# A change to a kernel

A Trainium2 kernel in raw Bass. Each change is traced through the code before it is run; then its result is given, and at the end why.

## The inputs

From the reference program:

~~~python
D_MODEL = 1024
BATCH = 1
SEQ = 128
DEPTH = 2
DEC_BATCH = 1
DEC_SEQ = 1024
PAST_LEN = 128
GRID_W = 64
Q_BLOCK = 128
ROPE_BASE = 10000.0
EPS = 1e-6
N_MIXERS = 4
GROUP_W = D_MODEL // N_MIXERS
D_MIX = N_MIXERS * GROUP_W
MLA_HEADS = 4
MLA_NOPE = 64
MLA_ROPE = 32
MLA_V = GROUP_W // MLA_HEADS
MLA_Q_RANK = D_MODEL // 4
MLA_KV_RANK = D_MODEL // 8
GQA_HEADS = 4
GQA_KV_HEADS = 2
GQA_HD = GROUP_W // GQA_HEADS
DIFF_HEADS = 4
DIFF_VD = GROUP_W // DIFF_HEADS
DIFF_HD = DIFF_VD // 2
HY_W = GROUP_W
HY_ORDER = 2
HY_CONV = 3
HY_EMB = 33
HY_BANDS = (HY_EMB - 1) // 2
HY_FFN = 64
HY_DECAY_MIN = 3.07
HY_DECAY_MAX = 15.35
SPLIT_SIZES = (MLA_Q_RANK, MLA_KV_RANK, MLA_ROPE, GROUP_W,
               GQA_HEADS * GQA_HD, GQA_KV_HEADS * GQA_HD, GQA_KV_HEADS * GQA_HD, GROUP_W,
               DIFF_HEADS * 2 * DIFF_HD, DIFF_HEADS * 2 * DIFF_HD, DIFF_HEADS * DIFF_VD, GROUP_W,
               3 * HY_W, GROUP_W)
P_IN = sum(SPLIT_SIZES)
~~~

The reference program's inputs, by name, type and shape:

~~~text
x_prompt: float32 [1, 128, 1024]
x_sample: float32 [1, 1024, 1024]
cache_mla_ckv: float32 [1, 2, 128, 128]
cache_mla_krope: float32 [1, 2, 128, 32]
cache_gqa_k: float32 [1, 2, 128, 2, 64]
cache_gqa_v: float32 [1, 2, 128, 2, 64]
cache_diff_k: float32 [1, 2, 128, 4, 64]
cache_diff_v: float32 [1, 2, 128, 4, 64]
c: float32 [1, 1024]
c_ctx: float32 [1024]
norm_pre: float32 [2, 1024]
norm_post: float32 [2, 1024]
ada_w: float32 [2, 1024, 3072]
ada_b: float32 [2, 3072]
w_in: float32 [2, 1024, 3488]
w_out: float32 [2, 1024, 1024]
mla_q_norm: float32 [2, 256]
mla_wq_b: float32 [2, 256, 384]
mla_kv_norm: float32 [2, 128]
mla_wkv_b: float32 [2, 128, 512]
gqa_q_norm: float32 [2, 64]
gqa_k_norm: float32 [2, 64]
diff_lq1: float32 [2, 32]
diff_lk1: float32 [2, 32]
diff_lq2: float32 [2, 32]
diff_lk2: float32 [2, 32]
diff_subln: float32 [2, 64]
hy_conv_w: float32 [2, 3, 768]
hy_conv_b: float32 [2, 768]
hy_fw1: float32 [2, 33, 64]
hy_fb1: float32 [2, 64]
hy_fw2: float32 [2, 64, 64]
hy_fb2: float32 [2, 64]
hy_fw3: float32 [2, 64, 1024]
hy_freq: float32 [2, 2, 64]
hy_decay: float32 [2, 256]
hy_bias: float32 [2, 2, 256]
~~~

## The kernel

This version passes the check below. Parts that the changes do not touch are left out, as marked.

~~~python
import math
from contextlib import ExitStack
import concourse.bass as bass
import numpy as np
from concourse import mybir
F32 = mybir.dt.float32
F32R = mybir.dt.float32r
ACT = mybir.ActivationFunctionType
ALU = mybir.AluOpType
AX = mybir.AxisListType
P = 128
D = 1024
KD = D // P
DEPTH = 2
NT = 8
TT = NT + 1
TOK = TT * P
CACHE, PROMPT = NT, NT + 1
# ... lines 19 to 22 left out
WC = 512
CHUNKS = {"hy0": (2464, 512), "hy1": (2976, 512), "mla": (0, 416), "mla_gate": (416, 256),
          "gqa": (672, 512), "gqa_gate": (1184, 256), "diff": (1440, 512), "diff_vg": (1952, 512)}
STREAM = [("ada", j) for j in range(6)] + [(c, 0) for c in CHUNKS] + [("out", 0), ("out", 1)]
SLOT = {c: n % 2 for n, c in enumerate(STREAM)}
# ... lines 28 to 32 left out
PARTS = ((0, 512), (512, 512), (1024, 128))
# ... lines 34 to 40 left out
HT = 0
W0 = HT + KD * TOK
OT = W0 + 2 * KD * WC
# ... lines 44 to 48 left out
TF = FREE
TI = TF + 4096
# ... lines 51 to 68 left out
KA = QA + 4 * TOK
# ... lines 70 to 72 left out
SLOTS = {"mla": PT, "gqa": KB, "diff0": KB, "diff1": KB}
PROB = {"mla": PT + 4 * 1152, "gqa": KB + 8 * 1152, "diff0": PT, "diff1": PT}
DD = PT + 6 * 1152
DQ, LAMQ, LAMP = DD + 512, OT + 4 * TOK + 1600, OT + 4 * TOK + 1728
OE = PT + 7 * 1152
ATT_END = OE + GW
QB_MLA = OT + 2 * TOK
TH = {"mla": GATE_T, "gqa": PT + 5504, "diff": KB + 4 * 1152}
ZB = PT
WQB = ZB + 2 * WC
# ... lines 83 to 88 left out
SPLIT = ZB + 2 * WC
ROPE_GQA = OT + 4 * TOK
# ... lines 91 to 93 left out
CKEY = {"gqa": GAINS + 384, "diff0": CKEY_DIFF, "diff1": CKEY_DIFF}
ROT = CKEY_DIFF + 128
SQ = ROT + 768
XN = (TI, TI + D, TI + 2 * D, TI + 3 * D, A_DEC, A_DEC + D)
RING = len(XN)
XR, GR, YN = B2, B2 + 3 * D, B2 + 5 * D
NARENA = max(ATT_END, HY_END + GW)
PAIRS = {"mla": ((0, 1), (2, 3)), "gqa": ((0, 1), (2, 3)), "diff0": ((0, 1),), "diff1": ((0, 1),)}
DK = {"mla": 96, "gqa": 64, "diff0": 32, "diff1": 32}
OUT_TILE = {"mla": 0, "gqa": 2, "diff0": 4, "diff1": 5, "hy": 6}
MAPS = {"mla": 1, "gqa": 1, "diff0": 2, "diff1": 2}
NSLOT = {"mla": 4, "gqa": 8, "diff0": 4, "diff1": 4}
QUERY_TILES = {1: [(0, 1), (2, 3), (4, 5), (6, 7), (NT,)], 2: [(t,) for t in range(TT)]}
BLOCKS = {g: [(tiles, p) for tiles in QUERY_TILES[MAPS[g]] for p in range(len(PAIRS[g]))] for g in PAIRS}
# ... lines 108 to 113 stand in the diff
SPLIT_W = {"gqa": 896, "diff0": 768, "diff1": 768}
N_CONST = 6
BARRIERS = 5
AHEAD = {"mla": 1, "gqa": 2, "diff0": 3, "diff1": 3}
def last_unit(grp, n):
    return max(u for u, x in enumerate(UNITS[grp]) if x[0] == n)
def first_unit(grp, n):
    return min(u for u, x in enumerate(UNITS[grp]) if x[0] == n)
# ... lines 122 to 126 left out
    return sum(pieces(grp, x) for x in range(u)) + j
# ... lines 128 to 133 left out
def late(grp, g):
    return bool(due(grp, g))
# ... lines 136 to 139 left out
def slot(grp, u):
    n, i, ti = UNITS[grp][u]
    if MAPS[grp] == 2:
        return 2 * (n % 2) + i
# ... lines 144 to 149 stand in the diff
    return ((PROMPT * P, P),) if t == NT else KEY_CHUNKS
def key_tile(t):
# ... lines 152 to 169 left out
    def up(self, name, key=None, n=1):
        s = self.raw(name)
        self.count[name] += n
        self.mark[name, self.layer, key] = self.mark[name, self.layer, "all"] = self.count[name]
        return s, n
    def now(self, name):
        return self.raw(name), self.count[name]
    def at(self, name, key=None, back=0):
        return self.raw(name), (self.known[1][name, self.layer - back, key] if self.known else 1)
    def all(self, name, back=0):
        return self.at(name, "all", back)
class Banks:
    def __init__(self, signals, known):
        self.s, self.known = signals, known
        self.filled, self.drains, self.last, self.jobs = {}, {}, {}, {}
# ... lines 185 to 207 left out
    def settled(self):
        return [(self.s.raw(f"bank{b}_drained"), v) for b, v in sorted(set(self.last.values()))]
    def found(self, job, part, back=0):
        return self.known[2][self.s.layer - back, job][part] if self.known else (0, 1, 1)[part]
# ... lines 212 to 215 left out
    def full(self, job, back=0):
        return self.s.raw(f"bank{self.bank(job, back)}_filled"), self.found(job, 1, back)
# ... lines 218 to 221 left out
def program(nc, I, outs, known=None):
    with ExitStack() as ctx:
        ctx.enter_context(nc.allow_non_contiguous_dma(reason="a few short parameter columns"))
        S = Signals(nc, ctx, known)
        K = Banks(S, known)
        def sb(name, shape):
            return ctx.enter_context(nc.sbuf_tensor(name, shape, F32))
# ... lines 229 to 231 left out
        def rounded(name, off, n):
            return nc.alloc_sbuf_tensor_at(name, [P, n], F32R, offset=arena_offset + 4 * off)
        q_parts = rounded("q_parts", QA, 4 * TOK)[:, :].rearrange("p (h n) -> p h n", h=4)
        k_parts = rounded("k_parts", KA, 4 * NKEY * P)[:, :].rearrange("p (h n) -> p h n", h=4)
# ... lines 236 to 241 stand in the diff
                return v
            g = "abcd"[:len(shape)]
            return v.rearrange(f"p ({' '.join(g)}) -> p {' '.join(g)}", **dict(zip(g, shape)))
        ident = sb("ident", [P, P])
        sel = sb("sel", [P, 2, P])
        csil = sb("csil", [P, KD, 2])
        craw = sb("craw", [P, KD, 2])
        mcol = sb("mcol", [P, 2 * KD, 2])
        gpre = sb("gpre", [P, KD])
# ... lines 251 to 264 left out
        hT = at(HT, KD, TOK)
        oT = at(OT, KD, TOK)
        W = at(W0, 2, KD, WC)
        xs, spectrum_kept, gates_kept = outs["xs"], outs["spectrum_kept"], outs["gates_kept"]
        def rows(t):
            return slice(t, NT * P, NT) if t < NT else slice(NT * P, TOK)
# ... lines 271 to 302 left out
        def _(sp):
# ... lines 304 to 313 left out
            for l in S.layers():
# ... lines 315 to 371 left out
                sp.dma_start(gates_kept, at(SGH, 2 * D)).then_inc(*S.up("gate_rows_kept", None, 16))
# ... lines 373 to 397 left out
                sp.wait_ge(*S.at("scores", ("mla", len(UNITS["mla"]) - 1)))
# ... lines 399 to 417 left out
                for i, v in enumerate(("diff_lq1", "diff_lk1", "diff_lq2", "diff_lk2")):
# ... lines 419 to 422 left out
                for part in range(2):
                    if part == 1:
# ... lines 425 to 427 left out
                    load(at(CKEY_DIFF, P), I["cache_diff_k"][0][bass.ds(l, 1)][:, :, 2 * part:2 * part + 2, :]
                         .rearrange("o p h n -> (o p) (h n)"), f"diff{part}_cache")
                    sp.wait_ge(*S.at("state_ready", f"diff{part}"))
                    sp.dma_start(outs["new_diff_k"][0][bass.ds(l, 1)][:, :, 2 * part:2 * part + 2, :]
                                 .rearrange("o p h n -> (o p) (h n)"),
                                 at(ZB + P, P)).then_inc(*S.up("state_stored", f"diff{part}", 16))
                    if part == 0:
                        sp.wait_ge(*K.emptied(("v", "diff", NT)))
                        sp.dma_start(outs["new_diff_v"][0][bass.ds(l, 1)].rearrange("o p h n -> (o p) (h n)"),
                                     at(VV + PROMPT * GW, GW)).then_inc(*S.up("values_stored", None, 16))
                chunk()
# ... lines 439 to 444 stand in the diff
                    load(at(TF, 4096), I["tab_f"], "transform_table")
                    S.layer = l
                sp.wait_ge(*S.at("squares_summed", ("diff1", len(HEADS_NORMED) - 1)))
                load(at(GR, 2 * D), gates_kept, "gate_rows_back")
                def store_x(t):
                    sp.wait_ge(*S.at("x_updated", t))
                    sp.dma_start(xs[bass.ds(l + 1, 1)][:, rows(t), :].rearrange("o p n -> (o p) n"),
                                 at(XR + (t % 3) * D, D)).then_inc(*S.up(f"x_stored{t % 3}", t, 16))
                for t in range(TT):
# ... lines 454 to 456 left out
                    load(at(XR + (t % 3) * D, D), xs[bass.ds(l, 1)][:, rows(t), :].rearrange("o p n -> (o p) n"),
                         f"xr{t % 3}_loaded", t)
# ... lines 459 to 469 left out
        def _(pe):
# ... lines 471 to 474 left out
            def mm(out, lhsT, rhs, start=True, stop=True):
                return nc.tensor.matmul(out, lhsT, rhs, start=start, stop=stop)
            def flip(out, src):
                n = src.shape[0]
# ... lines 479 to 498 left out
            for l in S.layers():
                if l >= 1:
                    pe.wait_ge(*S.at("sine", 2, 1))
                def weights(c, j=0):
                    pe.wait_ge(*S.at(f"weights{SLOT[c, j]}_loaded", (c, j)))
# ... lines 504 to 616 left out
                def gate(grp, c, c0, f, i, banks):
                    weights(c)
                    tok, n = PARTS[i]
# ... lines 620 to 687 left out
                def out_tile(grp, t, src, banks):
# ... lines 689 to 692 left out
                    last.then_inc(*K.done(("oT", grp, t)))
# ... lines 694 to 706 left out
                def attention(grp):
                    units, steps = UNITS[grp], tail_step(grp)
# ... lines 709 to 717 left out
                    def scores(x, chunk):
                        n, i, ti = units[x]
                        tiles, p = BLOCKS[grp][n]
                        t, m = tiles[ti], PAIRS[grp][p][i]
                        qs, parts = slice(t * P, (t + 1) * P), chunks(t)
                        if x >= 2 and chunk == 0:
                            pe.wait_ge(*S.at("exps", (grp, x - 2)))
                        for j, (c, w) in enumerate(parts):
                            if j != chunk:
                                continue
                            out, ks = bank[3 * (x % 2) + j][:, 0:w], slice(c, c + w)
                            if grp == "mla":
                                mm(out, q_parts[0:96, m, qs], k_parts[0:96, m, ks], True, False)
                                mm(out, q_parts[0:96, m, qs], k_low[0:96, m, ks], False, False)
                                last = mm(out, q_low[0:96, m, qs], k_parts[0:96, m, ks], False, True)
                            else:
                                mm(out, q_parts[:, m, qs], k_parts[:, m - m % 2, ks], True, False)
                                last = mm(out, q_parts[:, m, qs], k_parts[:, m - m % 2 + 1, ks], False, True)
                            if j == len(parts) - 1:
                                last.then_inc(*S.up("scores", (grp, x)))
                    def turn(u, j):
# ... lines 739 to 744 left out
                        kts = key_tiles(grp, n)[4 * j:4 * j + 4]
# ... lines 746 to 750 left out
                    def values(n):
                        kts, u0, u1 = key_tiles(grp, n), first_unit(grp, n), last_unit(grp, n)
                        tiles, p = BLOCKS[grp][n]
                        nq = P * len(tiles)
                        for kt in kts:
                            if kt == kts[0]:
                                take_bank(7, S.at("read_out", (grp, n)))
                                for eng in ("scalar", "vector"):
                                    own = [(u, j) for u in range(u0, u1 + 1) for j in range(pieces(grp, u))
                                           if piece_engine(grp, u, j) == eng]
                                    if own:
                                        pe.wait_ge(*S.at(f"turned_{eng}", (grp, piece_number(grp, *own[-1]))))
                            for i in range(2):
                                s0 = slot(grp, u0) + 2 * i
                                prob = at(SLOTS[grp], NSLOT[grp], TT, P)[:, s0:s0 + len(tiles), kts.index(kt), :]
                                vc = 64 * PAIRS[grp][p][i] if grp == "mla" else 64 * p
                                for w in range(2):
                                    row0 = 64 * i + 32 * w
                                    last = mm(bank[7][row0:row0 + 32, 0:nq].rearrange("p (a n) -> p a n", n=P),
                                              at(VV + kt * GW + vc + 32 * w, 32), prob, kt == kts[0], kt == kts[-1])
                        last.then_inc(*S.up("values", (grp, n)))
                        spread_sums(n, u0, len(tiles))
                    def spread_sums(n, u0, nt):
                        pe.wait_ge(*S.at("inverse_sums", (grp, n)))
                        for i in range(2):
                            for ti in range(nt):
                                c = 56 + 4 * (n % 2) + nt * i + ti
                                last = mm(bank[7][64 * i:64 * i + 64, GW + ti * P:GW + (ti + 1) * P],
# ... lines 779 to 784 left out
                    for g in range(steps):
                        burst, behind = due(grp, g), late(grp, g - 1)
                        new, old, last_turn = g < len(units), 0 <= g - 2 < len(units), 0 <= g - 3 < len(units)
                        for c in (0, 1, 2):
                            if new:
                                scores(g, c)
# ... lines 791 to 794 left out
                        for n in burst:
                            values(n)
                        if old:
                            turn(g - 2, 0)
                        if old and not late(grp, g):
                            turn(g - 2, 1)
                        if g == len(units):
                            pe.wait_ge(*S.at("exps", (grp, g - 2)))
                            pe.wait_ge(*S.at("exps", (grp, g - 1)))
                        if grp == "mla" and g in (len(units), len(units) + 2):
                            weights("gqa")
                            project("gqa", "proj", (g - len(units)) // 2, "gqa", 0, 512, [(g - len(units)) // 2])
                        if grp == "gqa" and len(units) <= g < len(units) + 3:
                            weights("diff")
                            diff_project("diff0", g - len(units), [g - len(units)])
                def out_product(t, half):
                    if (t, half) == (0, 0):
                        for x in range(2):
                            pe.wait_ge(*S.at("exps", ("diff1", 2 * len(UNITS["diff1"]) - 2 + x)))
                    for b, (n0, _) in enumerate(HEADS_NORMED):
# ... lines 815 to 823 stand in the diff
                    released = {}
                    def take_bank(b, after):
                        if b in released:
                            pe.wait_ge(*released[b])
                        released[b] = after
                    def scores(u, s):
                        n, i, _ = units[u]
                        t, x = BLOCKS[grp][n][0][0], 2 * u + s
                        if x >= 2:
                            pe.wait_ge(*S.at("exps", (grp, x - 2)))
                        for j, (c, w) in enumerate(chunks(t)):
                            last = mm(bank[3 * (x % 2) + j][:, 0:w], q_parts[0:96, 2 * i + s, t * P:(t + 1) * P],
                                      k_parts[0:96, 2 * i + s, c:c + w])
                        last.then_inc(*S.up("scores", (grp, x)))
                    def turn(u, j):
                        if not (0 <= u < len(units) and j < pieces(grp, u)):
# ... lines 840 to 842 left out
                        kts = key_tiles(grp, units[u][0])[4 * j:4 * j + 4]
                        take_bank(b, S.at("turned_scalar", (grp, number)))
# ... lines 845 to 851 stand in the diff
                            pe.wait_ge(*K.emptied(("v", "diff", NT)))
                            pe.wait_ge(*K.emptied(("v", grp, 1)))
                        pe.wait_ge(*S.at("turned_scalar", (grp, piece_number(grp, 2 * n + 1, pieces(grp, 2 * n + 1) - 1))))
                        for kt in kts:
                            for i in range(2):
                                prob = at(SLOTS[grp], 4, TT, P)[:, slot(grp, 2 * n + i), kts.index(kt), :]
                                for w in range(2):
# ... lines 859 to 864 stand in the diff
                        pe.wait_ge(*S.at("head_squares", (grp, b)))
                        take_bank(7, S.at("roots_begun", (grp, b)))
                        mm(bank[7][:, 0:(n1 - n0) * P], halves[:, :], at(DQ, (n1 - n0) * P), True, False)
                        for k in range(n1 - n0):
                            last = mm(bank[7][:, k * P:(k + 1) * P], at(TH["diff"] + k * P, P), ident[:, :],
                                      False, k == n1 - n0 - 1)
                        last.then_inc(*S.up("squares_summed", (grp, b)))
# ... lines 872 to 878 stand in the diff
                        if g < len(units):
                            scores(g, 1)
# ... lines 881 to 885 left out
                        for b in normed(g - 1):
                            head_squares(b)
# ... lines 888 to 896 stand in the diff
                        if grp == "diff0" and len(units) <= g < len(units) + 3:
                            diff_project("diff1", g - len(units), [g - len(units)])
                        if grp == "diff1" and g in OUT_AHEAD:
                            out_product(*OUT_AHEAD[g])
                def mla_latent(t):
                    pe.wait_ge(*S.at("latent", t))
                    ps = claim(("cT", t), K.next())
                    if t < TT:
                        for i in range(3):
                            last = flip(ps[:, i * P:(i + 1) * P], at(ZB + (t % 2) * WC + i * P, P))
# ... lines 907 to 909 left out
                def mla_expand(t):
                    pe.wait_ge(*K.emptied(("cT", t)))
                    if t < TT:
                        ps = claim(("q", t), K.next())
                        for k in range(2):
                            last = mm(ps[:, 0:384], at(CT + k * P, P), at(WQB + k * 384, 384), k == 0, k == 1)
                        last.then_inc(*K.done(("q", t)))
                    ps = claim(("kv", t), K.next())
                    mm(ps[:, :], at(CT + 2 * P, P), at(WKVB, 512)).then_inc(*K.done(("kv", t)))
# ... lines 919 to 1011 left out
        def _(act):
            def link(ins):
                ins.then_inc(*S.up("scalar_step"))
                act.wait_ge(*S.now("scalar_step"))
# ... lines 1016 to 1024 left out
            for l in S.layers():
# ... lines 1026 to 1031 left out
                def square(t):
                    act.wait_ge(*S.at(f"x{t % RING}_loaded", t))
# ... lines 1034 to 1075 left out
                for f in range(6):
# ... lines 1077 to 1079 left out
                    for i in range(3):
# ... lines 1081 to 1083 left out
                        nc.scalar.copy(dst, B(job, 512 if i < 2 else P)).then_inc(*K.drained(job))
# ... lines 1085 to 1091 left out
                    if f >= 1:
                        drain_uT = f - 1
                        for g in (0,):
                            job = ("uT", drain_uT, g)
                            act.wait_ge(*K.full(job))
                            nc.scalar.copy(at(XV, TT, 768)[:, 0:4, drain_uT * P:(drain_uT + 1) * P],
# ... lines 1098 to 1122 left out
                for o in range(2):
                    if o == 1:
                        act.wait_ge(*S.at("rows_joined", (0, 1)))
                    for a0 in (0, 2, 1, 3):
                        for p in range(2):
                            job = ("Z", o, a0, p)
                            act.wait_ge(*K.full(job))
                            nc.scalar.copy(at(B2 + (a0 * 2 + p) * 512, 512), B(job)).then_inc(*K.drained(job))
                    act.wait_ge(*K.full(("Zp", o)))
                    nc.scalar.copy(at(B2 + 4096, 512), B(("Zp", o))).then_inc(*K.drained(("Zp", o)))
# ... lines 1133 to 1146 left out
                def attention(grp):
                    units = UNITS[grp]
# ... lines 1149 to 1161 left out
                    def take(u, j):
                        if not (0 <= u < len(units) and j < pieces(grp, u) and piece_engine(grp, u, j) == "scalar"):
                            return
                        n, number = units[u][0], piece_number(grp, u, j)
                        nk, b = len(key_tiles(grp, n)[4 * j:4 * j + 4]), turn_bank(grp, u, j)
                        back = NSLOT[grp] // 4
                        if n >= back:
                            act.wait_ge(*S.at("values", (grp, n - back)))
                        act.wait_ge(*S.at("turned", (grp, number)))
                        nc.scalar.copy(at(SLOTS[grp] + slot(grp, u) * 1152 + 512 * j, nk * P), bank[b][:, 0:nk * P]
                                       ).then_inc(*S.up("turned_scalar", (grp, number)))
                    nc.scalar.preload_act_table_set("natural_log_exp_and_others")
                    for g in range(tail_step(grp)):
                        if late(grp, g - 1):
                            take(g - 3, 1)
                        take(g - 3, 2)
                        if not late(grp, g):
                            take(g - 2, 0)
                        if g < len(units):
                            exps(g)
                        if late(grp, g):
                            take(g - 2, 0)
                def out_square(t, half):
# ... lines 1185 to 1188 left out
                    if t >= 2:
                        act.wait_ge(*K.emptied(("y", t - 2, 1)))
# ... lines 1191 to 1196 stand in the diff
                        x, parts = 2 * u + m, chunks(BLOCKS[grp][units[u][0]][0][0])
                        nk, w = len(parts), parts[0][1]
# ... lines 1199 to 1212 left out
                    def take(u, j):
                        if not (0 <= u < len(units) and j < pieces(grp, u)):
                            return
                        n, number = units[u][0], piece_number(grp, u, j)
                        nk, b = len(key_tiles(grp, n)[4 * j:4 * j + 4]), turn_bank(grp, u, j)
                        if j == 0 and n >= 2:
                            act.wait_ge(*S.at("values", (grp, n - 2)))
                        act.wait_ge(*S.at("turned", (grp, number)))
                        nc.scalar.copy(at(SLOTS[grp] + slot(grp, u) * 1152 + 512 * j, nk * P), bank[b][:, 0:nk * P]
                                       ).then_inc(*S.up("turned_scalar", (grp, number)))
                    def head_roots(b):
                        nq = P * (HEADS_NORMED[b][1] - HEADS_NORMED[b][0])
# ... lines 1225 to 1229 left out
                    def keep_samples(half):
                        job, c = ("v", grp, half), P * int(grp[4])
                        act.wait_ge(*K.full(job))
                        nc.scalar.copy(at(VV, NKEY, GW)[:, 4 * half:4 * half + 4, c:c + P],
                                       B(job).rearrange("p (a n) -> p a n", a=4)).then_inc(*K.drained(job))
                    nc.scalar.preload_act_table_set("natural_log_exp_and_others")
                    for g in range(tail_step(grp)):
# ... lines 1237 to 1240 left out
                        if g < len(units):
# ... lines 1242 to 1244 left out
                        for b in normed(g - 1):
                            head_roots(b)
                        if g % 2:
                            take(g - 3, 2)
                        if g < len(units):
# ... lines 1250 to 1255 stand in the diff
                    job = ("v", "diff", NT)
                    act.wait_ge(*K.full(job))
                    nc.scalar.copy(at(VV + PROMPT * GW, GW), B(job, GW)).then_inc(*K.drained(job))
                for i in range(TT + 3):
                    if i < TT:
                        job, z = ("proj", "mla", i), ZB + (i % 2) * WC
# ... lines 1262 to 1265 left out
                        nc.scalar.copy(at(z, 416), B(job, 416)).then_inc(*K.drained(job))
# ... lines 1267 to 1281 left out
                    if 1 <= i <= TT + 1:
                        t = i - 1
                        if t < TT:
# ... lines 1285 to 1288 left out
                            nc.scalar.copy(at(QS, 384), B(job, 384)).then_inc(*K.drained(job))
# ... lines 1290 to 1293 left out
                        kt = CACHE if t == TT else key_tile(t)
                        kv = B(job).rearrange("p (h n) -> p h n", h=MLA_HEADS)
                        nc.scalar.copy(at(VV + kt * GW, MLA_HEADS, 64), kv[:, :, 64:128])
                        nc.scalar.copy(at(QS + 384, MLA_HEADS, 96)[:, :, 0:64], kv[:, :, 0:64]).then_inc(*K.drained(job))
                    if 2 <= i <= TT + 2:
                        job, t = ("kT", i - 2), i - 2
                        kt = CACHE if t == TT else key_tile(t)
# ... lines 1301 to 1307 left out
                for grp in ("gqa", "diff0", "diff1"):
                    rows, pn = (128, 512) if grp == "gqa" else (96, 256)
                    def parts_turned(t):
# ... lines 1311 to 1315 left out
                        job, kt = ("kT", grp, t), CACHE if t == TT else key_tile(t)
                        act.wait_ge(*K.full(job))
                        if grp == "gqa":
                            ps = B(job).rearrange("p (a b n) -> p a b n", a=2, b=2)
                            kp = k_parts[:, :, kt * P:(kt + 1) * P].rearrange("p (a b) n -> p a b n", a=2)
                            nc.scalar.copy(kp[:, :, 0, :], ps[:, :, 0, :])
                            nc.scalar.copy(kp[0:64, :, 1, :], ps[0:64, :, 1, :]).then_inc(*K.drained(job))
                        else:
                            nc.scalar.copy(k_parts[0:96, :, kt * P:(kt + 1) * P],
                                           B(job, parts=96).rearrange("p (a n) -> p a n", a=4)).then_inc(*K.drained(job))
                    order = six if grp == "gqa" else [(int(grp[4]), i) for i in range(3)]
                    for i in range(TT + 1):
                        if i < TT:
                            job, z = ("proj", grp, i), ZB + (i % 2) * WC
# ... lines 1330 to 1333 left out
                            ins = nc.scalar.copy(at(z, nz), B(job)[:, 0:nz])
                            if grp == "gqa":
                                ins = nc.scalar.copy(at(VV + key_tile(i) * GW, P), B(job)[:, 384:512])
# ... lines 1337 to 1351 left out
                        attention(grp)
                    else:
# ... lines 1354 to 1362 stand in the diff
                            nc.scalar.activation(at(F_ARG, HALF), at(F_ARG, HALF), ACT.Sin).then_inc(*S.up("sine", n))
        @block.vector
        def _(v):
            def link(ins, name="vector_step", key=None):
                ins.then_inc(*S.up(name, key))
                v.wait_ge(*S.now(name))
            def tt(out, a, b, op):
                return nc.vector.tensor_tensor(out, a, b, op)
# ... lines 1371 to 1375 left out
            def network_angle(n, step, angle):
                x, kk = at(F_ARG, HALF), at(F_K, HALF)
                link(nc.vector.tensor_scalar(kk, x, 1.0 / TWO_PI, MAGIC, ALU.mult, ALU.add), step)
                link(nc.vector.tensor_scalar(kk, kk, MAGIC, None, ALU.subtract), step)
                for part in (PI_A, PI_B, PI_C):
                    link(nc.vector.scalar_tensor_tensor(x, kk, -part, x, ALU.mult, ALU.add), step)
                nc.vector.tensor_scalar(x, x, -PI_SAFE, PI_SAFE, ALU.max, ALU.min).then_inc(*S.up(angle, n))
            v.wait_ge(*S.all("first_params"))
            for n in (1, 2):
# ... lines 1385 to 1387 left out
                for i, (c, w) in enumerate(HALF_PARTS):
# ... lines 1389 to 1397 left out
            for l in S.layers():
# ... lines 1399 to 1405 left out
                nc.vector.tensor_copy(at(A_CSIL, KD, 32)[:, :, 0:2], csil[:, :, :]).then_inc(*S.up("silu_columns"))
# ... lines 1407 to 1610 left out
                def attention(grp):
                    units, tile0 = UNITS[grp], OUT_TILE[grp]
                    def maxima(x):
# ... lines 1614 to 1616 left out
                        v.wait_ge(*S.at("scores", (grp, x)))
# ... lines 1618 to 1620 left out
                    def take(u, j):
# ... lines 1622 to 1626 left out
                        if n >= back:
                            v.wait_ge(*S.at("values", (grp, n - back)))
# ... lines 1629 to 1638 left out
                    def finish(n):
# ... lines 1640 to 1642 left out
                        out = oT[:, tile0 + p, q0:q0 + nq]
# ... lines 1644 to 1647 left out
                    for g in range(tail_step(grp)):
                        if late(grp, g - 1):
                            take(g - 3, 1)
                        take(g - 3, 2)
                        if g < len(units):
# ... lines 1653 to 1655 left out
                        if not late(grp, g):
# ... lines 1657 to 1660 left out
                def out_norm(t):
# ... lines 1662 to 1665 left out
                    rstd(("out", t), (st[:, c + 2:c + 3], D))
# ... lines 1667 to 1670 left out
                    for half in range(2):
                        job = ("y", t, half)
# ... lines 1673 to 1678 stand in the diff
                        x, parts = 2 * u + m, chunks(BLOCKS[grp][units[u][0]][0][0])
                        nk, w, b0 = len(parts), parts[0][1], 3 * (x % 2)
                        v.wait_ge(*S.at("scores", (grp, x)))
# ... lines 1682 to 1684 left out
                    def mix(u):
                        w = P * len(key_tiles(grp, units[u][0]))
# ... lines 1687 to 1690 left out
                    def read_out(n):
                        v.wait_ge(*S.at("values", (grp, n)))
                        nc.vector.tensor_copy(at(DD + n % 4 * P, P), bank[7][:, 0:P]).then_inc(*S.up("read_out", (grp, n)))
                    def squares(b):
                        n0, n1 = HEADS_NORMED[b]
                        nu, c, d = 2 * (n1 - n0), 24 + 2 * n0 % 16, at(DD, (n1 - n0) * P)
                        s0 = st[:, c:c + nu].unsqueeze(2).to_broadcast([P, nu, 64])
                        nc.vector.scalar_tensor_tensor(at(TH["diff"], nu, 64), s0, 64 * EPS, s0, ALU.mult, ALU.mult)
                        v.wait_ge(*S.at("read_out", (grp, n1 - 1)))
                        tt(at(DQ, (n1 - n0) * P), d, d, ALU.mult).then_inc(*S.up("head_squares", (grp, b)))
                    def head_norm(b):
                        n0, n1 = HEADS_NORMED[b]
                        nq = (n1 - n0) * P
                        out = oT[:, OUT_TILE[grp], n0 * P:n1 * P]
                        v.wait_ge(*S.at("head_roots", (grp, b)))
                        link(tt(at(DD, nq), at(DD, nq), at(DQ, nq), ALU.mult))
                        nc.vector.scalar_tensor_tensor(out, at(DD, nq), gcol[:, :], out, ALU.mult, ALU.mult
                                                       ).then_inc(*S.up("normed", (grp, b)))
                    for g in range(tail_step(grp)):
                        if g < len(units):
                            maxima(g, 0)
                            maxima(g, 1)
                        if 0 <= g - 1 < len(units):
                            mix(g - 1)
                        for b in normed(g - 2):
                            head_norm(b)
                        for n in due(grp, g):
                            if n >= 4 and n % 4 == 0:
                                v.wait_ge(*S.at("normed", (grp, n // 4 - 1)))
                            read_out(n)
                        for b in normed(g):
# ... lines 1722 to 1727 stand in the diff
                    job = ("cT", t)
                    v.wait_ge(*K.full(job))
# ... lines 1730 to 1738 left out
                for i in range(TT + 3):
                    if 1 <= i <= TT:
                        latent_turned(i - 1)
                    if i < TT:
                        c, z = 4 * (i % 2), ZB + (i % 2) * WC
# ... lines 1744 to 1756 left out
                    if 2 <= i <= TT + 2:
                        t = i - 2
                        job = ("kT", t)
                        kt = CACHE if t == TT else key_tile(t)
                        if t < TT:
                            v.wait_ge(*S.at("q_high", t))
                            q = slice(t * P, (t + 1) * P)
                            nc.vector.scalar_tensor_tensor(
                                q_low[0:96, :, q], B(("qT", t), parts=96).rearrange("p (h n) -> p h n", h=MLA_HEADS),
                                DK["mla"] ** -0.5, q_parts[0:96, :, q].bitcast(F32), ALU.mult, ALU.subtract
                            ).then_inc(*K.drained(("qT", t)))
                        v.wait_ge(*S.at("k_high", t))
                        ks = slice(kt * P, (kt + 1) * P)
                        tt(k_low[0:96, :, ks], B(job, parts=96).rearrange("p (h n) -> p h n", h=MLA_HEADS),
                           k_parts[0:96, :, ks].bitcast(F32), ALU.subtract).then_inc(*K.drained(job))
# ... lines 1772 to 1780 left out
                def split(grp, t, x, q, k):
# ... lines 1782 to 1803 left out
                    tt(kd[:, :, 2, :], k, kd[:, :, 0, :].bitcast(F32), ALU.subtract).then_inc(*S.up("split", (grp, t)))
                for grp, nh, n in (("gqa", 6, 64), ("diff0", 8, 32), ("diff1", 8, 32)):
# ... lines 1806 to 1817 left out
                    for i in range(TT + 1):
# ... lines 1819 to 1823 left out
                        z = ZB + (i % 2) * WC
# ... lines 1825 to 1842 left out
                    if grp == "diff0":
                        v.wait_ge(*S.at("lambda_exps"))
                        link(tt(lamv[:, 6:7], lamv[:, 3:4], lamv[:, 2:3], ALU.subtract))
                        link(tt(lamv[:, 6:7], lamv[:, 6:7], lamv[:, 4:5], ALU.subtract), "lambda_made")
                    if grp == "gqa":
                        attention(grp)
                    else:
# ... lines 1850 to 1857 stand in the diff
                            for i, (c, w) in enumerate(HALF_PARTS):
                                job = (f"f{n}", i)
# ... lines 1860 to 1864 left out
        def _(pool):
            def link(ins, name="pool_step", key=None):
                ins.then_inc(*S.up(name, key))
                pool.wait_ge(*S.now(name))
            def tt(out, a, b, op):
                return nc.gpsimd.tensor_tensor(out, a, b, op)
            def inverse_root(key, x):
                pool.wait_ge(*S.at("variance", key))
                tt(x, x, mhalf[:, 0:x.shape[1]], ALU.pow).then_inc(*S.up("inverse_root", key))
# ... lines 1874 to 1876 left out
            for l in S.layers():
                def mix_factors(grp):
                    for u in range(len(UNITS[grp])):
                        s0, s1, c = (st[:, a:a + 1] for a in (24 + u % 16, 40 + u % 16, 64 + u % 2))
                        pool.wait_ge(*S.at("exps", (grp, 2 * u + 1)))
                        if u >= 2:
                            pool.wait_ge(*S.at("mixed", (grp, u - 2)))
# ... lines 1884 to 1889 stand in the diff
                         "butterfly_diffs", key)
                    if src == dst:
# ... lines 1892 to 1898 left out
                    tt(X[:, lo, :, 1, :], M[:, 2, :, 1, :], M[:, 3, :, 0, :], ALU.subtract)
                    for t in rows[2:3]:
                        inverse_root(("x", t), st[:, t:t + 1])
                    tt(X[:, hi, :, 0, :], M[:, 2, :, 0, :], M[:, 3, :, 1, :], ALU.subtract)
# ... lines 1903 to 1933 left out
                nc.gpsimd.tensor_copy(at(OT, 2 * TOK), at(SG_MLA, 2 * TOK)).then_inc(*S.up("mla_gate_moved"))
                pool.wait_ge(*S.at("mla_params"))
                for t in range(TT + 1):
# ... lines 1937 to 1944 left out
                    src = at(CROPE, 32) if t == TT else at(ZB + (t % 2) * WC + 384, 32)
# ... lines 1946 to 1952 left out
                stage_end(pool)
                pool.wait_ge(*S.at("lambda_made"))
# ... lines 1955 to 1960 stand in the diff
                    pool.wait_ge(*K.emptied(("y", t, 1)))
                    pool.wait_ge(*S.at(f"xr{t % 3}_loaded", t))
                    x = at(XR + (t % 3) * D, D)
                    tt(x, x, at(YN + (t % 2) * D, D), ALU.add).then_inc(*S.up("x_updated", t))
# ... lines 1965 to 2034 left out
~~~

## The check

Each version is built for the chip and then run in the instruction-level simulator with its race detector on. The run must end, and the outputs must be finite and agree with the reference within bounds. A version can fail by a data race, a semaphore race, a deadlock, NaN or inf, wrong values, a read of memory that it has not written, or a refusal by the build. The simulator fills memory that was never written with NaN and refuses most reads of bytes that still belong to an earlier tile.

## Change 1, to the kernel above

~~~diff
--- before.py
+++ after.py
@@ -108,6 +108,7 @@
 HEADS_NORMED = ((0, 4), (4, 8), (8, 9))
 VALUE_FILL = {0: (0, 0), 1: (0, 2), 2: (1, 0), 3: (1, 2)}
 OUT_AHEAD = {18: (0, 0), 19: (0, 1), 20: (1, 0), 21: (1, 1), 22: (2, 0), 23: (2, 1)}
+OUTPUT_HALVES = {14: 0, 18: 1, 20: 2, 22: 3}
 UNITS = {g: [(n, i, ti) for n, (tiles, p) in enumerate(BLOCKS[g]) for i in range(2) for ti in range(len(tiles))]
          for g in PAIRS}
 KEY_CHUNKS = ((0, 384), (384, 384), (768, 384))
@@ -144,6 +145,8 @@
     return (n % 2) * 4 * (NSLOT[grp] == 8) + 2 * i + ti
 def normed(g):
     return [b for b, (n0, n1) in enumerate(HEADS_NORMED) if g == 2 * (n1 - 1) + 4]
+def output_slot(t):
+    return 0 if t == 0 else 1 + (t - 1) % 3
 def tail_step(grp):
     return len(UNITS[grp]) + 6
 def chunks(t):
@@ -236,6 +239,13 @@
         q_low = rounded("q_low", QB_MLA, 4 * TOK)[:, :].rearrange("p (h n) -> p h n", h=4)
         k_low = rounded("k_low", KB, 4 * NKEY * P)[:, :].rearrange("p (h n) -> p h n", h=4)
         split_buf = rounded("split_buf", SPLIT, 2 * 896)
+        def high_home(n):
+            return HT + n * WC if n < 14 else TI + 3 * D + (n - 14) * WC
+        w_high = [rounded(f"w_high{n}", high_home(n), WC) for n in range(2 * KD)]
+        w_low = [rounded(f"w_low{n}", W0 + n * WC, WC) for n in range(2 * KD)]
+        o_high = [rounded(f"o_high{n}", off, D)[:, :].rearrange("p (k n) -> p k n", k=KD)
+                  for n, off in enumerate((HT + KD * D, TI, TI + D, TI + 2 * D))]
+        o_low = rounded("o_low", OT, KD * TOK)[:, :].rearrange("p (k n) -> p k n", k=KD)
         def at(off, *shape, parts=P, base=0):
             v = R[base:base + parts, off:off + int(np.prod(shape))]
             if len(shape) == 1:
@@ -439,6 +449,7 @@
                 chunk()
                 sp.wait_ge(*S.at("scores", ("diff1", 2 * len(UNITS["diff1"]) - 1)))
                 if l + 1 < DEPTH:
+                    sp.wait_ge(*K.full(("y", 0, 1)))
                     load_network(sp, l + 1, "next_params")
                     load_rest(sp, l + 1, "next_params")
                     S.layer = l + 1
@@ -815,9 +826,14 @@
                         if t == n0 and half == 0:
                             pe.wait_ge(*S.at("normed", ("diff1", b)))
                     weights("out", half)
+                    pe.wait_ge(*S.at("w_low", 2 * KD - 1 if half else KD - 1))
+                    pe.wait_ge(*S.at("o_low", t))
                     ps = claim(("y", t, half), K.front())
                     for k in range(KD):
-                        last = mm(ps[:, :], oT[:, k, t * P:(t + 1) * P], W[:, half, k, :], k == 0, k == KD - 1)
+                        n, high, low = half * KD + k, o_high[output_slot(t)][:, k, :], o_low[:, k, t * P:(t + 1) * P]
+                        mm(ps[:, :], high, w_high[n][:, :], k == 0, False)
+                        mm(ps[:, :], high, w_low[n][:, :], False, False)
+                        last = mm(ps[:, :], low, w_high[n][:, :], False, k == KD - 1)
                     last.then_inc(*K.done(("y", t, half)))
                 def diff_attention(grp):
                     units, steps = UNITS[grp], tail_step(grp)
@@ -845,7 +861,7 @@
                         for a in range(len(kts)):
                             last = flip(bank[b][:, a * P:(a + 1) * P], at(PROB[grp] + (u % 4) * 1152 + (4 * j + a) * P, P))
                         last.then_inc(*S.up("turned", (grp, number)))
-                    def values(n):
+                    def values(n, between):
                         kts = key_tiles(grp, n)
                         take_bank(7, S.at("read_out", (grp, n)))
                         if n == 0:
@@ -859,6 +875,8 @@
                                     row0, vc = 64 * i + 32 * w, P * int(grp[4]) + 64 * i + 32 * w
                                     last = mm(bank[7][row0:row0 + 32, 0:P], at(VV + kt * GW + vc, 32), prob,
                                               kt == kts[0], kt == kts[-1])
+                            if kt == kts[len(kts) // 2]:
+                                between()
                         last.then_inc(*S.up("values", (grp, n)))
                     def head_squares(b):
                         n0, n1 = HEADS_NORMED[b]
@@ -872,7 +890,7 @@
                     for w in K.settled():
                         pe.wait_ge(*w)
                     for g in range(steps):
-                        if g < len(units):
+                        if g == 0:
                             scores(g, 0)
                         if g % 2:
                             turn(g - 3, 1)
@@ -888,9 +906,14 @@
                         turn(g - 3, 2)
                         if g % 2:
                             turn(g - 2, 1)
+                        def next_scores():
+                            if g + 1 < len(units):
+                                scores(g + 1, 0)
+                        if not late(grp, g):
+                            next_scores()
                         turn(g - 2, 0)
                         for n in due(grp, g):
-                            values(n)
+                            values(n, next_scores)
                         if grp == "diff0" and g == len(units):
                             pe.wait_ge(*S.at("exps", (grp, 2 * g - 2)))
                             pe.wait_ge(*S.at("exps", (grp, 2 * g - 1)))
@@ -1191,6 +1214,13 @@
                     nc.scalar.activation(at(YN + 2 * D, 512), B(job), ACT.Square,
                                          accum_out=st[:, 8 * (t % 2) + half:8 * (t % 2) + half + 1]
                                          ).then_inc(*S.up("out_squares", (t, half)))
+                def round_output(t):
+                    for b, (n0, n1) in enumerate(HEADS_NORMED):
+                        if n0 <= t < n1:
+                            act.wait_ge(*S.at("normed", ("diff1", b)))
+                    if t >= 4:
+                        act.wait_ge(*K.full(("y", t - 3, 1)))
+                    nc.scalar.copy(o_high[output_slot(t)][:, :, :], oT[:, :, t * P:(t + 1) * P]).then_inc(*S.up("o_high", t))
                 def diff_attention(grp):
                     units = UNITS[grp]
                     def exps(u, m):
@@ -1250,6 +1280,8 @@
                             exps(g, 1)
                         if g == 1:
                             keep_samples(0)
+                        if grp == "diff1" and g in OUTPUT_HALVES:
+                            round_output(OUTPUT_HALVES[g])
                         if grp == "diff1" and g in OUT_AHEAD:
                             out_square(*OUT_AHEAD[g])
                 def keep_prompt_values():
@@ -1354,9 +1386,12 @@
                         diff_attention(grp)
                     if grp != "diff1":
                         stage_end(act)
+                round_output(4)
                 for t in range(3, TT):
                     for half in range(2):
                         out_square(t, half)
+                    if t + 2 < TT:
+                        round_output(t + 2)
                     for n in (1, 2):
                         if t == NETWORK_AT[n] + 1 and l + 1 < DEPTH:
                             act.wait_ge(*S.at("angle", n))
@@ -1673,6 +1708,11 @@
                         nc.vector.scalar_tensor_tensor(at(YN + (t % 2) * D + half * 512, 512), B(job), st[:, c + 2:c + 3],
                                                        at(GR + s * D + half * 512, 512), ALU.mult, ALU.mult
                                                        ).then_inc(*K.drained(job))
+                def output_rest(t):
+                    v.wait_ge(*S.at("o_high", t))
+                    low = o_low[:, :, t * P:(t + 1) * P]
+                    tt(low, low.bitcast(F32), o_high[output_slot(t)][:, :, :].bitcast(F32), ALU.subtract
+                       ).then_inc(*S.up("o_low", t))
                 def diff_attention(grp):
                     units = UNITS[grp]
                     def maxima(u, m):
@@ -1722,6 +1762,8 @@
                             squares(b)
                         if grp == "diff1" and g in (20, 22):
                             out_norm((g - 20) // 2)
+                        if grp == "diff1" and g - 1 in OUTPUT_HALVES:
+                            output_rest(OUTPUT_HALVES[g - 1])
                 v.wait_ge(*S.at("mla_params"))
                 v.wait_ge(*S.at("mla_gains"))
                 def latent_turned(t):
@@ -1850,8 +1892,11 @@
                         diff_attention(grp)
                     if grp != "diff1":
                         stage_end(v)
+                output_rest(4)
                 for t in range(2, TT):
                     out_norm(t)
+                    if 3 <= t < TT - 2:
+                        output_rest(t + 2)
                     for n in (1, 2):
                         if t == NETWORK_AT[n] and l + 1 < DEPTH:
                             v.wait_ge(*K.full((f"f{n}", 1)))
@@ -1884,6 +1929,17 @@
                         link(tt(c, s1, minus1[:, :], ALU.pow))
                         link(tt(c, c, s0, ALU.mult))
                         tt(c, c, lamv[:, 6:7], ALU.mult).then_inc(*S.up("mix_factor", (grp, u)))
+                        if grp == "diff1" and u >= 4:
+                            split_weights(u - 4)
+                def split_weights(n):
+                    half, k = n // KD, n % KD
+                    if n == 0:
+                        pool.wait_ge(*K.full(("v", "diff1", 1)))
+                    if k == 0:
+                        pool.wait_ge(*S.at(f"weights{SLOT['out', half]}_loaded", ("out", half)))
+                    link(nc.gpsimd.tensor_copy(w_high[n][:, :], W[:, half, k, :]))
+                    tt(w_low[n][:, :], w_low[n][:, :].bitcast(F32), w_high[n][:, :].bitcast(F32), ALU.subtract
+                       ).then_inc(*S.up("w_low", n))
                 def butterfly(key, src, mid, dst, sign, rows=()):
                     E, M, X = at(src, 4, 2, 2, GW), at(mid, 4, 2, 2, GW), at(dst, 4, 2, 2, GW)
                     link(tt(at(mid + 2 * D, 2 * D), at(src, 2 * D), at(src + 2 * D, 2 * D), ALU.subtract),
@@ -1955,6 +2011,8 @@
                 mix_factors("diff0")
                 stage_end(pool)
                 mix_factors("diff1")
+                for n in (14, 15):
+                    split_weights(n)
                 for t in range(TT):
                     inverse_root(("out", t), st[:, 8 * (t % 2) + 2:8 * (t % 2) + 3])
                     pool.wait_ge(*K.emptied(("y", t, 0)))
~~~

### Trace

1. The hunks, in order.
- `OUTPUT_HALVES`: steps 14, 18, 20, 22 map to tiles 0 to 3.
- `output_slot`: tile 0 gets slot 0, tiles 1 to 8 cycle through slots 1, 2, 3.
- New F32R names over the arena: `w_high[0..15]`, `w_low[0..15]`, `o_high[0..3]`, `o_low`.
- SP: waits for `("y", 0, 1)` full before the next layer's parameter loads.
- PE `out_product`: waits on `w_low` and `o_low`, then issues three matmuls per k.
- PE `values` gains `between()`; `scores(g+1, 0)` moves into step g (banks 0 to 2).
- ACT `round_output`: copies oT columns into `o_high`, signals `o_high`.
- DVE `output_rest`: subtracts in place on `o_low`, signals `o_low`.
- Pool `split_weights`: copies into `w_high`, subtracts in place on `w_low`, signals `w_low`.

2. Addresses, in fp32 elements.
- HT = 0, W0 = 8·1152 = 9216, OT = 9216 + 8192 = 17408.
- `w_high[0..13]` cover 0..7168 and `o_high[0]` covers 8192..9216. Both lie inside hT and are disjoint.
- `o_high[1..3]` cover TI..TI+3072 and `w_high[14..15]` cover TI+3072..TI+4096.
- `w_low[n]` at W0 + 512n is exactly `W[:, n//8, n%8, :]`. `o_low` is exactly oT.
- `("out", 0)` is STREAM entry 14 and `("out", 1)` is entry 15, so their slots are 0 and 1, matching `half`. NARENA does not grow.

3. Is hT overwritten while PE still reads it?
- UNITS["diff1"] has 9·2 = 18 units. `split_weights(u - 4)` runs for u = 4..17, giving n = 0..13; 14 and 15 follow the loop. All 16 keys exist.
- n = 0 waits on `K.full(("v", "diff1", 1))`, the last value fill (VALUE_FILL steps 2 and 3). That wait orders the first write into hT.
- ACT writes `o_high[0]` at g = 14, after `normed` block 0, which derives from PE work later than step 3. This one is closed through `normed`.

4. Is the TI region still in use?
- QA and KA relative to TI are in left-out lines.
- The first TI write is `round_output(1)` at g = 18, after `exps(17, 1)` on ACT, which consumes the last scores.
- Pool writes n = 14 and 15 after `pool.wait_ge(exps, 35)`. Both sets of writes follow the last reads of q_parts and k_parts.
- The targets of `load_network` and `load_rest` are left out.

5. Ring reuse of `o_high`.
- Tile 4 uses slot 1 + 3%3 = 1, last held by tile 1; the wait is `K.full(("y", 1, 1))`.
- Tile 8 uses slot 1 + 7%3 = 2, last held by tile 5; the wait is on `("y", 5, 1)`.
- The increment sits on the last matmul, and matmuls complete in program order (the Trainium skill, TensorE: Matmul & The Clock Gate).
- DVE's read of the old slot is covered too, because PE waited on `o_low` for tile t−3 before that fill. No race here.

6. Can the new waits form a cycle? `tail_step` = 24.
- `normed(g)` fires at 10, 18, 20, so `head_norm` runs at DVE steps 12, 20, 22.
- PE (0,0) at g = 18 needs `w_low` 7 (pool u = 11) and `o_low` 0 (ACT 14, DVE 15).
- PE (0,1) at g = 19 needs `w_low` 15, which needs only exps 35 and `mixed` 15.
- (1,0) at g = 20 needs ACT 18 and DVE 19. (2,0) at g = 22 needs ACT 20 and DVE 21.
- Tile 3 comes from ACT 22 and DVE 23, inside range(24).
- Tail: ACT rounds tile 4, then t+2 for t = 3..6 (tiles 5 to 8). DVE uses `3 <= t < 7`, the same set. `o_low` 5 follows `out_norm(3)`, which needs only y 3.
- Pool u = 12 waits for the `("out", 1)` load. The conditions inside `chunk()` are left out.
- Every printed edge points backwards in step number.

7. The moved scores.
- `scores(g+1, 0)` has x = 2g+2, uses banks 0 to 2, and waits on exps 2g, which was the previous reader of those banks.
- Each g calls `next_scores` once: directly when not late, otherwise inside `values` at `kts[len//2]` (index 4 of 9, or 0 of 1).
- The open accumulation in bank 7 is untouched, since `start=True` clears bits only in the bank written (the Trainium skill, PSUM — Partial Sum Buffer).
- The wait now precedes `turn(g - 2, 0)`. Whether ACT takes that piece before `exps(g, 0)` is in left-out lines 1237 to 1244.

8. Operands and arithmetic.
- Matmuls: lhsT [128,128] F32R, rhs [128,512] F32R, output one bank; `start` only on the first of 24, `stop` on the last.
- high·high + high·low + low·high drops only low·low.
- Pool operands are all in SBUF, and `link` orders the copy before the subtraction.
- On whether GpSimd may write float32r, the Trainium skill does not say; this point is left open.

9. Who writes `w_low[n]` under that name before its first read?
- The weight chunk arrives by DMA into the W slot, a view of the arena tensor R. The copy reads it through R: `tensor_copy(w_high[n][:, :], W[:, half, k, :])`.
- The next line reads `w_low[n][:, :].bitcast(F32)` as in0. `w_low0` is a separate tensor from `alloc_sbuf_tensor_at`, and this subtraction is the first instruction to name it at all.
- No line in the diff writes it earlier, and left-out code cannot name a tensor the change introduces.
- The printed uses of older aliases go the other way. `q_low` and `k_low` are written from PSUM sources. `k_parts` is written by `nc.scalar.copy` and is read by `.bitcast(F32)` only after the `k_high` wait.
- So at layer 0, diff1, u = 4, the bytes W0..W0+512 were last written under R and are read under `w_low0`. The check refuses most reads of bytes that still belong to an earlier tile.

10. The same question for `o_low`.
- `round_output` reads through `oT`, which is R. `output_rest` reads `low.bitcast(F32)`.
- Those columns were written through `oT`, by `finish` and `head_norm` among others, never as `o_low`. This is the same fault, first reached at DVE step 15, later than pool u = 4.
- `o_high` and `w_high` are written under their own names before being read, so they are sound.

11. Weighing.
- Steps 3, 5 and 6 close on quoted waits; the open points of steps 4, 6, 7 and 8 have no printed line that shows a failure.
- Steps 9 and 10 hold on every schedule, because they depend on names and not on timing.
- The first to be met is the read of `w_low[0]` in `split_weights(0)` in layer 0.
- The forecast is a refused read of bytes that belong to another tensor. A build refusal of the GpSimd float32r write is a less likely alternative.

Verdict before the run: it reads memory that it has not written, or goes out of bounds (chance of passing: 20 in 100).

### Result

The version read memory that it had not written, or went out of bounds.

~~~text
RuntimeError: Attempt to read data for sbuf tensor w_low0_71 (id: 28) accessed memory that's potentially conflicting with
  - arena_49 (line 233, 
~~~

## Trying a fix

Step 9 found this: the refused read is `w_low0_71` (id 28), on bytes held by `arena_49` (line 233, where the message is cut). The subtraction must read them through `W`, the name that loaded them. Step 10's twin in `output_rest` must read through `oT`.

~~~diff
--- before.py
+++ after.py
@@ -1712,5 +1712,5 @@
                     v.wait_ge(*S.at("o_high", t))
                     low = o_low[:, :, t * P:(t + 1) * P]
-                    tt(low, low.bitcast(F32), o_high[output_slot(t)][:, :, :].bitcast(F32), ALU.subtract
+                    tt(low, oT[:, :, t * P:(t + 1) * P], o_high[output_slot(t)][:, :, :].bitcast(F32), ALU.subtract
                        ).then_inc(*S.up("o_low", t))
                 def diff_attention(grp):
@@ -1939,5 +1939,5 @@
                         pool.wait_ge(*S.at(f"weights{SLOT['out', half]}_loaded", ("out", half)))
                     link(nc.gpsimd.tensor_copy(w_high[n][:, :], W[:, half, k, :]))
-                    tt(w_low[n][:, :], w_low[n][:, :].bitcast(F32), w_high[n][:, :].bitcast(F32), ALU.subtract
+                    tt(w_low[n][:, :], W[:, half, k, :], w_high[n][:, :].bitcast(F32), ALU.subtract
                        ).then_inc(*S.up("w_low", n))
                 def butterfly(key, src, mid, dst, sign, rows=()):
~~~

Both subtractions now read bytes under the name that wrote them, and their outputs claim the same bytes for `w_low` and `o_low` before PE reads them. Addresses, shapes, dtypes and semaphore counts stay the same. Each instruction still works in place, element for element, now across two names. The remaining risk is a fault that the refusal hid: a race over the reused hT or TI bytes with a load in a left-out line, or a wait cycle through `chunk()`. Chance of passing: 77 in 100.

The patched version was refused by the build.

~~~text
DOES NOT COMPILE: (TensorTensor: I-18814)Source Kernel "kernel:"File "kernel.py",line 1405 [INTERNAL_ERROR] [NCC_IBIR228] State buffer allocation failed: total size of tensors that need to be allocated in state buffer to execute I-18814 exceeds state buffer per-partition capacity.
Total accessed bytes per partition: 250376
Tensor details:
arena_49: 209408 Bytes per Partition and total of: 26804224 Bytes in SB
o_high0_87: 4096 Bytes per Partition and total of: 524288 Bytes in SB
o_low_91: 36864 Bytes per Partition and total of: 4718592 Bytes in SB
SB partition size: 229376
[cut]
~~~

### A second try, on top of the first

The first try's cause is not refuted, but its patch fell short: the build refused it before the simulator could test either read. The build charges every tensor an instruction names at full size, aliases included. The new subtraction in `output_rest` names `arena_49` (209408 bytes), `o_high0_87` (4096) and `o_low_91` (36864): 250368 together, 250376 in the message, against 229376. Before the patch it named only the last two. Reading through `oT` is still needed, so `o_low` must be smaller. Its 36864 bytes are eight rows of 4608. Four rows with the other two tensors give 231936, still too much; two rows (9216) give 222720. `split_weights` names the arena and two tensors of 2048 bytes, 213504, and needs no cut.

~~~diff
--- before.py
+++ after.py
@@ -246,5 +246,6 @@
         o_high = [rounded(f"o_high{n}", off, D)[:, :].rearrange("p (k n) -> p k n", k=KD)
                   for n, off in enumerate((HT + KD * D, TI, TI + D, TI + 2 * D))]
-        o_low = rounded("o_low", OT, KD * TOK)[:, :].rearrange("p (k n) -> p k n", k=KD)
+        o_low = [rounded(f"o_low{j}", OT + 2 * j * TOK, 2 * TOK)[:, :].rearrange("p (k n) -> p k n", k=2)
+                 for j in range(KD // 2)]
         def at(off, *shape, parts=P, base=0):
             v = R[base:base + parts, off:off + int(np.prod(shape))]
@@ -831,5 +832,6 @@
                     ps = claim(("y", t, half), K.front())
                     for k in range(KD):
-                        n, high, low = half * KD + k, o_high[output_slot(t)][:, k, :], o_low[:, k, t * P:(t + 1) * P]
+                        n, high = half * KD + k, o_high[output_slot(t)][:, k, :]
+                        low = o_low[k // 2][:, k % 2, t * P:(t + 1) * P]
                         mm(ps[:, :], high, w_high[n][:, :], k == 0, False)
                         mm(ps[:, :], high, w_low[n][:, :], False, False)
@@ -1711,7 +1713,10 @@
                 def output_rest(t):
                     v.wait_ge(*S.at("o_high", t))
-                    low = o_low[:, :, t * P:(t + 1) * P]
-                    tt(low, oT[:, :, t * P:(t + 1) * P], o_high[output_slot(t)][:, :, :].bitcast(F32), ALU.subtract
-                       ).then_inc(*S.up("o_low", t))
+                    cols = slice(t * P, (t + 1) * P)
+                    for j in range(KD // 2):
+                        ks = slice(2 * j, 2 * j + 2)
+                        last = tt(o_low[j][:, :, cols], oT[:, ks, cols],
+                                  o_high[output_slot(t)][:, ks, :].bitcast(F32), ALU.subtract)
+                    last.then_inc(*S.up("o_low", t))
                 def diff_attention(grp):
                     units = UNITS[grp]
~~~

The largest instruction that names the arena now totals 222720 bytes, 6656 below the limit, and each read names the tensor that wrote its bytes. The four subtractions are disjoint, and only the last one signals, so counts stay the same; `squares` already signals its unsignalled vector write through the next instruction. The pairs cover `oT` exactly. What remains is a hidden fault: a race over reused hT or TI bytes with left-out code, or a strided read judged by its whole span. Chance of passing: 77 in 100.

The patched version passed the check.

The run confirms that the reads through `W` and `oT` are accepted and that pairs of rows fit; it was not on a chip. Bytes and values stay as before, so only the check is satisfied, and the split stays at the price of four vector subtractions per tile. Both reads were changed together, so no run shows that the old read in `output_rest` would have been refused. "The largest instruction that names the arena" holds only for printed lines, and the first forecast missed the build's limit.

## Why change 1 failed

The rule comes from the check: most reads under one tensor name are refused while the bytes belong to another. Before the change the matmul in `out_product` read these bytes through `W` and `oT`, views of the arena under whose name they had been written.

The first try's run adds a rule of the build: the tensors that one instruction names are added at full size, overlapping aliases included, and the sum must fit the partition. An alias used beside the arena therefore has to be small.

By the code, both spellings of either read address the same bytes as fp32 after the same waits. A chip would read the same data either way, and only the checker objects.

The trace in hindsight. The forecast was right, and step 9 decided it.

Three claims in step 6 are false. "needs only exps 35 and `mixed` 15": `w_low` 15 also follows the pool's waits on both `("out", half)` loads and on `("v", "diff1", 1)`. "Every printed edge points backwards": `scores(g + 1, 0)`, issued in PE step g, waits on exps 2g of unit g, the same step. "needs only y 3": `out_norm(3)` also calls `rstd(("out", t), ...)`, and the pool's `inverse_root(("out", 3), ...)` follows its wait on `xr2_loaded` for tile 2. In step 4, "The first TI write is `round_output(1)`" is not shown: the pool's writes for n = 14 and 15 also follow exps 35, and no printed wait orders them against it. In step 7, "The wait now precedes `turn(g - 2, 0)`" holds only when the step is not late; in a late step `next_scores` runs inside `values`, after that turn.

The patched version keeps the GpSimd float32r write left open in step 8, and the build accepted it. Its pass shows no failure in the check from the open points of steps 4, 6 and 7. Left-out lines carried step 3 ("the last value fill") and step 7 (`due`, `key_tiles`). Steps 9 and 10 weighed the names but not the build's total for an instruction, which decided how step 10's read could be mended.

To carry over. When a change places a new tensor name over arena bytes that already hold data and updates them in place, check the first access under that name. If it is a read, the simulator refuses it in most cases; the first read then has to use the name that wrote the bytes. Then add up the full sizes of the tensors that the instruction names, because the build counts aliases separately.
